# A change to a kernel

A Trainium2 kernel in raw Bass. Each change is traced through the code before it is run; then its result is given, and at the end why.

## The inputs

From the reference program:

~~~python
D_MODEL = 1024
BATCH = 1
SEQ = 128
DEPTH = 2
DEC_BATCH = 1
DEC_SEQ = 1024
PAST_LEN = 128
GRID_W = 64
Q_BLOCK = 128
ROPE_BASE = 10000.0
EPS = 1e-6
N_MIXERS = 4
GROUP_W = D_MODEL // N_MIXERS
D_MIX = N_MIXERS * GROUP_W
MLA_HEADS = 4
MLA_NOPE = 64
MLA_ROPE = 32
MLA_V = GROUP_W // MLA_HEADS
MLA_Q_RANK = D_MODEL // 4
MLA_KV_RANK = D_MODEL // 8
GQA_HEADS = 4
GQA_KV_HEADS = 2
GQA_HD = GROUP_W // GQA_HEADS
DIFF_HEADS = 4
DIFF_VD = GROUP_W // DIFF_HEADS
DIFF_HD = DIFF_VD // 2
HY_W = GROUP_W
HY_ORDER = 2
HY_CONV = 3
HY_EMB = 33
HY_BANDS = (HY_EMB - 1) // 2
HY_FFN = 64
HY_DECAY_MIN = 3.07
HY_DECAY_MAX = 15.35
SPLIT_SIZES = (MLA_Q_RANK, MLA_KV_RANK, MLA_ROPE, GROUP_W,
               GQA_HEADS * GQA_HD, GQA_KV_HEADS * GQA_HD, GQA_KV_HEADS * GQA_HD, GROUP_W,
               DIFF_HEADS * 2 * DIFF_HD, DIFF_HEADS * 2 * DIFF_HD, DIFF_HEADS * DIFF_VD, GROUP_W,
               3 * HY_W, GROUP_W)
P_IN = sum(SPLIT_SIZES)
~~~

The reference program's inputs, by name, type and shape:

~~~text
x_prompt: float32 [1, 128, 1024]
x_sample: float32 [1, 1024, 1024]
cache_mla_ckv: float32 [1, 2, 128, 128]
cache_mla_krope: float32 [1, 2, 128, 32]
cache_gqa_k: float32 [1, 2, 128, 2, 64]
cache_gqa_v: float32 [1, 2, 128, 2, 64]
cache_diff_k: float32 [1, 2, 128, 4, 64]
cache_diff_v: float32 [1, 2, 128, 4, 64]
c: float32 [1, 1024]
c_ctx: float32 [1024]
norm_pre: float32 [2, 1024]
norm_post: float32 [2, 1024]
ada_w: float32 [2, 1024, 3072]
ada_b: float32 [2, 3072]
w_in: float32 [2, 1024, 3488]
w_out: float32 [2, 1024, 1024]
mla_q_norm: float32 [2, 256]
mla_wq_b: float32 [2, 256, 384]
mla_kv_norm: float32 [2, 128]
mla_wkv_b: float32 [2, 128, 512]
gqa_q_norm: float32 [2, 64]
gqa_k_norm: float32 [2, 64]
diff_lq1: float32 [2, 32]
diff_lk1: float32 [2, 32]
diff_lq2: float32 [2, 32]
diff_lk2: float32 [2, 32]
diff_subln: float32 [2, 64]
hy_conv_w: float32 [2, 3, 768]
hy_conv_b: float32 [2, 768]
hy_fw1: float32 [2, 33, 64]
hy_fb1: float32 [2, 64]
hy_fw2: float32 [2, 64, 64]
hy_fb2: float32 [2, 64]
hy_fw3: float32 [2, 64, 1024]
hy_freq: float32 [2, 2, 64]
hy_decay: float32 [2, 256]
hy_bias: float32 [2, 2, 256]
~~~

## The kernel

This version passes the check below. Parts that the changes do not touch are left out, as marked.

~~~python
import math
from contextlib import ExitStack
import concourse.bass as bass
import numpy as np
from concourse import mybir
F32 = mybir.dt.float32
F32R = mybir.dt.float32r
ACT = mybir.ActivationFunctionType
ALU = mybir.AluOpType
AX = mybir.AxisListType
P = 128
D = 1024
# ... lines 13 to 102 left out
OUT_TILE = {"mla": 0, "gqa": 2, "diff0": 4, "diff1": 5, "hy": 6}
# ... lines 104 to 110 left out
UNITS = {g: [(n, i, ti) for n, (tiles, p) in enumerate(BLOCKS[g]) for i in range(2) for ti in range(len(tiles))]
# ... lines 112 to 126 left out
    return sum(pieces(grp, x) for x in range(u)) + j
# ... lines 128 to 131 left out
def due(grp, g):
    return [n for n in range(len(BLOCKS[grp])) if g == values_step(grp, n)]
def late(grp, g):
    return bool(due(grp, g))
def turn_bank(grp, u, j):
    if MAPS[grp] == 2:
        return (7, 6, 7)[j] if u % 2 else (6, 6, 7)[j]
    return (6, 7, 6)[j] if due(grp, u + 2) else (7, 6, 7)[j]
# ... lines 140 to 144 left out
def normed(g):
    return [b for b, (n0, n1) in enumerate(HEADS_NORMED) if g == 2 * (n1 - 1) + 4]
def tail_step(grp):
    return len(UNITS[grp]) + 6
# ... lines 149 to 176 left out
    def at(self, name, key=None, back=0):
        return self.raw(name), (self.known[1][name, self.layer - back, key] if self.known else 1)
# ... lines 179 to 221 left out
def program(nc, I, outs, known=None):
    with ExitStack() as ctx:
        ctx.enter_context(nc.allow_non_contiguous_dma(reason="a few short parameter columns"))
        S = Signals(nc, ctx, known)
# ... lines 226 to 245 left out
        def at(off, *shape, parts=P, base=0):
            v = R[base:base + parts, off:off + int(np.prod(shape))]
            if len(shape) == 1:
                return v
            g = "abcd"[:len(shape)]
            return v.rearrange(f"p ({' '.join(g)}) -> p {' '.join(g)}", **dict(zip(g, shape)))
# ... lines 252 to 476 left out
        def _(pe):
# ... lines 478 to 505 left out
            for l in S.layers():
# ... lines 507 to 713 left out
                def attention(grp):
                    units, steps = UNITS[grp], tail_step(grp)
                    turned_by = {}
                    for u in range(len(units)):
# ... lines 718 to 724 left out
                    def scores(x, chunk):
                        n, i, ti = units[x]
# ... lines 727 to 744 left out
                    def turn(u, j):
                        n = units[u][0]
# ... lines 747 to 757 left out
                    def values(n):
# ... lines 759 to 761 left out
                        for kt in kts:
                            if kt == kts[0]:
                                take_bank(7, S.at("read_out", (grp, n)))
# ... lines 765 to 791 left out
                    for g in range(steps):
                        burst, behind = due(grp, g), late(grp, g - 1)
                        new, old, last_turn = g < len(units), 0 <= g - 2 < len(units), 0 <= g - 3 < len(units)
# ... lines 795 to 807 left out
                        if g == len(units):
                            pe.wait_ge(*S.at("exps", (grp, g - 2)))
                            pe.wait_ge(*S.at("exps", (grp, g - 1)))
                        if grp == "mla" and g in (len(units), len(units) + 2):
                            weights("gqa")
                            project("gqa", "proj", (g - len(units)) // 2, "gqa", 0, 512, [(g - len(units)) // 2])
                        if grp == "gqa" and len(units) <= g < len(units) + 3:
                            weights("diff")
                            diff_project("diff0", g - len(units), [g - len(units)])
                def out_product(t, half):
# ... lines 818 to 820 left out
                    for b, (n0, _) in enumerate(HEADS_NORMED):
                        if t == n0 and half == 0:
                            pe.wait_ge(*S.at("normed", ("diff1", b)))
# ... lines 824 to 837 left out
                def diff_attention(grp):
                    units, steps = UNITS[grp], tail_step(grp)
# ... lines 840 to 844 left out
                    def scores(u, s):
                        n, i, _ = units[u]
# ... lines 847 to 853 left out
                    def turn(u, j):
                        if not (0 <= u < len(units) and j < pieces(grp, u)):
# ... lines 856 to 858 left out
                        kts = key_tiles(grp, units[u][0])[4 * j:4 * j + 4]
# ... lines 860 to 863 left out
                    def values(n, between):
                        kts = key_tiles(grp, n)
                        take_bank(7, S.at("read_out", (grp, n)))
# ... lines 867 to 891 left out
                    for g in range(steps):
# ... lines 893 to 896 left out
                        if g < len(units):
# ... lines 898 to 903 left out
                        for b in normed(g - 1):
# ... lines 905 to 908 left out
                        def next_scores():
                            if g + 1 < len(units):
# ... lines 911 to 914 left out
                        for n in due(grp, g):
                            values(n, next_scores)
                        if grp == "diff0" and g == len(units):
                            pe.wait_ge(*S.at("exps", (grp, 2 * g - 2)))
                            pe.wait_ge(*S.at("exps", (grp, 2 * g - 1)))
                        if grp == "diff0" and len(units) <= g < len(units) + 3:
                            diff_project("diff1", g - len(units), [g - len(units)])
# ... lines 922 to 1034 left out
        def _(act):
# ... lines 1036 to 1047 left out
            for l in S.layers():
# ... lines 1049 to 1169 left out
                def attention(grp):
                    units = UNITS[grp]
                    def exps(x):
                        n, i, ti = units[x]
# ... lines 1174 to 1179 left out
                        act.wait_ge(*S.at("maxima", (grp, x)))
# ... lines 1181 to 1184 left out
                    def take(u, j):
                        if not (0 <= u < len(units) and j < pieces(grp, u) and piece_engine(grp, u, j) == "scalar"):
                            return
                        n, number = units[u][0], piece_number(grp, u, j)
# ... lines 1189 to 1196 left out
                    for g in range(tail_step(grp)):
# ... lines 1198 to 1202 left out
                        if g < len(units):
# ... lines 1204 to 1220 left out
                def round_output(t):
                    for b, (n0, n1) in enumerate(HEADS_NORMED):
                        if n0 <= t < n1:
                            act.wait_ge(*S.at("normed", ("diff1", b)))
# ... lines 1225 to 1227 left out
                def diff_attention(grp):
                    units = UNITS[grp]
                    def exps(u, m):
                        x, parts = 2 * u + m, chunks(BLOCKS[grp][units[u][0]][0][0])
# ... lines 1232 to 1241 left out
                        act.wait_ge(*S.at("maxima", (grp, x)))
# ... lines 1243 to 1246 left out
                    def take(u, j):
                        if not (0 <= u < len(units) and j < pieces(grp, u)):
                            return
                        n, number = units[u][0], piece_number(grp, u, j)
# ... lines 1251 to 1269 left out
                    for g in range(tail_step(grp)):
# ... lines 1271 to 1274 left out
                        if g < len(units):
# ... lines 1276 to 1278 left out
                        for b in normed(g - 1):
# ... lines 1280 to 1282 left out
                        if g < len(units):
# ... lines 1284 to 1405 left out
        def _(v):
# ... lines 1407 to 1438 left out
            for l in S.layers():
# ... lines 1440 to 1651 left out
                def attention(grp):
                    units, tile0 = UNITS[grp], OUT_TILE[grp]
                    def maxima(x):
                        n, i, ti = units[x]
                        parts = chunks(BLOCKS[grp][n][0][ti])
                        nk, w, b0 = len(parts), parts[0][1], 3 * (x % 2)
                        v.wait_ge(*S.at("scores", (grp, x)))
                        nc.vector.tensor_reduce(st[:, 16 + x % 4:17 + x % 4],
                                                psum[:, 512 * b0:512 * (b0 + nk)].rearrange("p (c n) -> p c n", c=nk)[:, :, 0:w],
                                                AX.XY, ALU.max, negate=True).then_inc(*S.up("maxima", (grp, x)))
                    def take(u, j):
                        if not (0 <= u < len(units) and j < pieces(grp, u) and piece_engine(grp, u, j) == "vector"):
                            return
                        n, number = units[u][0], piece_number(grp, u, j)
# ... lines 1666 to 1679 left out
                    def finish(n):
                        tiles, p = BLOCKS[grp][n]
                        q0, nq = tiles[0] * P, P * len(tiles)
                        O, R = bank[7][:, 0:nq], bank[7][:, GW:GW + nq]
                        out = oT[:, tile0 + p, q0:q0 + nq]
                        v.wait_ge(*S.at("sums_spread", (grp, n)))
                        link(tt(at(OE, nq), O, out, ALU.mult))
                        nc.vector.scalar_tensor_tensor(out, at(OE, nq), 0.5, R, ALU.mult, ALU.mult
                                                       ).then_inc(*S.up("read_out", (grp, n)))
                    for g in range(tail_step(grp)):
                        if late(grp, g - 1):
                            take(g - 3, 1)
                        take(g - 3, 2)
                        if g < len(units):
                            maxima(g)
                        for n in due(grp, g):
                            finish(n)
                        if not late(grp, g):
                            take(g - 2, 1)
                        for n in range(len(BLOCKS[grp])):
                            if g == last_unit(grp, n) + 1:
                                inverse_sums(n)
                def out_norm(t):
                    c = 8 * (t % 2)
                    s = int(t == NT)
                    v.wait_ge(*S.at("out_squares", (t, 1)))
                    link(tt(st[:, c + 2:c + 3], st[:, c:c + 1], st[:, c + 1:c + 2], ALU.add))
                    rstd(("out", t), (st[:, c + 2:c + 3], D))
                    if t == 0:
                        v.wait_ge(*S.at("gate_rows_back"))
                    if t >= 2:
                        v.wait_ge(*S.at("x_updated", t - 2))
                    for half in range(2):
                        job = ("y", t, half)
                        nc.vector.scalar_tensor_tensor(at(YN + (t % 2) * D + half * 512, 512), B(job), st[:, c + 2:c + 3],
                                                       at(GR + s * D + half * 512, 512), ALU.mult, ALU.mult
                                                       ).then_inc(*K.drained(job))
                def weights_rest(half):
                    v.wait_ge(*S.at("w_high", (half, 1)))
                    v.wait_ge(*K.full(("y", 2, half)))
                    for part in range(2):
                        last = tt(w_low[2 * half + part][:, :, :], W[:, half, 4 * part:4 * part + 4, :],
                                  w_high[2 * half + part][:, :, :].bitcast(F32), ALU.subtract)
                    last.then_inc(*S.up("w_low", half))
                def output_rest(t):
                    v.wait_ge(*S.at("o_high", t))
                    if t >= 6:
                        v.wait_ge(*K.full(("y", t - 3, 1)))
                    tt(o_low[t % 3][:, :, :], oT[:, :, t * P:(t + 1) * P], o_high[t % 3][:, :, :].bitcast(F32), ALU.subtract
                       ).then_inc(*S.up("o_low", t))
                def diff_attention(grp):
                    units = UNITS[grp]
                    def maxima(u, m):
                        x, parts = 2 * u + m, chunks(BLOCKS[grp][units[u][0]][0][0])
                        nk, w, b0 = len(parts), parts[0][1], 3 * (x % 2)
                        v.wait_ge(*S.at("scores", (grp, x)))
                        nc.vector.tensor_reduce(st[:, 16 + x % 4:17 + x % 4],
                                                psum[:, 512 * b0:512 * (b0 + nk)].rearrange("p (c n) -> p c n", c=nk)[:, :, 0:w],
                                                AX.XY, ALU.max, negate=True).then_inc(*S.up("maxima", (grp, x)))
                    def mix(u):
                        w = P * len(key_tiles(grp, units[u][0]))
                        c = st[:, 64 + u % 2:65 + u % 2]
                        v.wait_ge(*S.at("mix_factor", (grp, u)))
                        p0, p1 = at(PROB[grp] + (u % 4) * 1152, w), at(PROB[grp] + (4 + u % 2) * 1152, w)
                        nc.vector.scalar_tensor_tensor(p0, p1, c, p0, ALU.mult, ALU.add).then_inc(*S.up("mixed", (grp, u)))
                    def read_out(n):
                        v.wait_ge(*S.at("values", (grp, n)))
                        nc.vector.tensor_copy(at(DD + n % 4 * P, P), bank[7][:, 0:P]).then_inc(*S.up("read_out", (grp, n)))
                    def squares(b):
                        n0, n1 = HEADS_NORMED[b]
                        nu, c, d = 2 * (n1 - n0), 24 + 2 * n0 % 16, at(DD, (n1 - n0) * P)
                        s0 = st[:, c:c + nu].unsqueeze(2).to_broadcast([P, nu, 64])
                        nc.vector.scalar_tensor_tensor(at(TH["diff"], nu, 64), s0, 64 * EPS, s0, ALU.mult, ALU.mult)
                        v.wait_ge(*S.at("read_out", (grp, n1 - 1)))
                        tt(at(DQ, (n1 - n0) * P), d, d, ALU.mult).then_inc(*S.up("head_squares", (grp, b)))
                    def head_norm(b):
                        n0, n1 = HEADS_NORMED[b]
                        nq = (n1 - n0) * P
                        out = oT[:, OUT_TILE[grp], n0 * P:n1 * P]
                        v.wait_ge(*S.at("head_roots", (grp, b)))
# ... lines 1760 to 1779 stand in the diff
                            output_rest(3)
                v.wait_ge(*S.at("mla_params"))
                v.wait_ge(*S.at("mla_gains"))
                def latent_turned(t):
                    job = ("cT", t)
                    v.wait_ge(*K.full(job))
                    if t >= 1:
                        v.wait_ge(*K.full(("kv", t - 1)))
                    if t == TT:
                        nc.vector.tensor_copy(at(CT + 2 * P, P), B(job)[:, 2 * P:3 * P]).then_inc(*K.drained(job))
                        return
                    for i in range(3):
                        last = nc.vector.tensor_scalar(at(CT + i * P, P), B(job)[:, i * P:(i + 1) * P], mg[:, i:i + 1],
                                                       None, ALU.mult)
                    last.then_inc(*K.drained(job))
                for i in range(TT + 3):
                    if 1 <= i <= TT:
                        latent_turned(i - 1)
                    if i < TT:
                        c, z = 4 * (i % 2), ZB + (i % 2) * WC
                        v.wait_ge(*S.at("latent_squares", i))
                        rstd(("latent", i), (st[:, c:c + 1], 256), (st[:, c + 1:c + 2], P))
                        link(nc.vector.tensor_scalar(at(z, GW), at(z, GW), st[:, c:c + 1], None, ALU.mult))
                        link(nc.vector.tensor_scalar(at(z + GW, P), at(z + GW, P), st[:, c + 1:c + 2], None, ALU.mult),
                             "latent", i)
                        if i < NT:
                            rope(at(z + 384, 1, 32), 1, 32, i, ("k_roped", i), ROPE_MLA, ROT_MLA)
                        else:
                            tt(at(CKVOUT, P), at(z + GW, P), at(KVGAIN, P), ALU.mult).then_inc(*S.up("state_ready", "mla"))
                    if i == TT:
                        nc.vector.memset(st[:, 73:74], 0.0).then_inc(*S.up("latent", TT))
                    if i == TT + 1:
                        latent_turned(TT)
                    if 2 <= i <= TT + 2:
                        t = i - 2
                        job = ("kT", t)
                        kt = CACHE if t == TT else key_tile(t)
                        if t < TT:
                            v.wait_ge(*S.at("q_high", t))
                            q = slice(t * P, (t + 1) * P)
                            nc.vector.scalar_tensor_tensor(
                                q_low[0:96, :, q], B(("qT", t), parts=96).rearrange("p (h n) -> p h n", h=MLA_HEADS),
                                DK["mla"] ** -0.5, q_parts[0:96, :, q].bitcast(F32), ALU.mult, ALU.subtract
                            ).then_inc(*K.drained(("qT", t)))
                        v.wait_ge(*S.at("k_high", t))
                        ks = slice(kt * P, (kt + 1) * P)
                        tt(k_low[0:96, :, ks], B(job, parts=96).rearrange("p (h n) -> p h n", h=MLA_HEADS),
                           k_parts[0:96, :, ks].bitcast(F32), ALU.subtract).then_inc(*K.drained(job))
                    if 1 <= i <= TT:
                        t = i - 1
                        v.wait_ge(*K.emptied(("q", t)))
                        if t < NT:
                            rope(at(QS, MLA_HEADS, 96)[:, :, 64:96], MLA_HEADS, 32, t, ("q_roped", t), ROPE_MLA, ROT_MLA)
                        else:
                            nc.vector.memset(st[:, 72:73], 0.0).then_inc(*S.up("q_roped", t))
                attention("mla")
                stage_end(v)
                def split(grp, t, x, q, k):
                    sp_t = split_buf[:, (t % 2) * 896:(t % 2) * 896 + SPLIT_W[grp]]
                    if t >= 2:
                        v.wait_ge(*K.full(("kT", grp, t - 2)))
                    n = 64 if grp == "gqa" else 32
                    if grp == "gqa":
                        qd = sp_t[:, 0:512].rearrange("p (a b n) -> p a b n", a=4, b=2)
                        kd = sp_t[:, 512:896].rearrange("p (a b n) -> p a b n", a=2, b=3)
                        qh, ql = qd[:, :, 0, :], qd[:, :, 1, :]
                    else:
                        qd = sp_t[:, 0:384].rearrange("p (a b n) -> p a b n", a=4, b=3)
                        kd = sp_t[:, 384:768].rearrange("p (a b n) -> p a b n", a=4, b=3)
                        qh, ql = qd[:, :, 0, :], qd[:, :, 1, :]
                    nk = kd.shape[1]
                    scale = DK[grp] ** -0.5
                    if q is not None:
                        nc.vector.tensor_scalar(qh, q, scale, None, ALU.mult)
                        if grp != "gqa":
                            nc.vector.tensor_scalar(qd[:, :, 2, :], q, scale, None, ALU.mult)
                    nc.vector.tensor_copy(kd[:, :, 1, :], k)
                    link(nc.vector.tensor_copy(kd[:, :, 0, :], k))
                    if q is not None:
                        nc.vector.scalar_tensor_tensor(ql, q, scale, qh.bitcast(F32), ALU.mult, ALU.subtract)
# ... lines 1860 to 2095 left out
~~~

## The check

Each version is built for the chip and then run in the instruction-level simulator with its race detector on. The run must end, and the outputs must be finite and agree with the reference within bounds. A version can fail by a data race, a semaphore race, a deadlock, NaN or inf, wrong values, a read of memory that it has not written, or a refusal by the build. The simulator fills memory that was never written with NaN and refuses most reads of bytes that still belong to an earlier tile.

## Change 1, to the kernel above

~~~diff
--- before.py
+++ after.py
@@ -1760,20 +1760,26 @@
                         link(tt(at(DD, nq), at(DD, nq), at(DQ, nq), ALU.mult))
                         nc.vector.scalar_tensor_tensor(out, at(DD, nq), gcol[:, :], out, ALU.mult, ALU.mult
                                                        ).then_inc(*S.up("normed", (grp, b)))
-                    for g in range(tail_step(grp)):
-                        if g < len(units):
-                            maxima(g, 0)
-                            maxima(g, 1)
-                        if 0 <= g - 1 < len(units):
-                            mix(g - 1)
-                        for b in normed(g - 2):
-                            head_norm(b)
+                    def read_outs(g):
                         for n in due(grp, g):
                             if n >= 4 and n % 4 == 0:
                                 v.wait_ge(*S.at("normed", (grp, n // 4 - 1)))
                             read_out(n)
                         for b in normed(g):
                             squares(b)
+                    for g in range(tail_step(grp)):
+                        if g < len(units):
+                            maxima(g, 0)
+                        if g <= len(units):
+                            read_outs(g - 1)
+                        if g < len(units):
+                            maxima(g, 1)
+                        if 0 <= g - 1 < len(units):
+                            mix(g - 1)
+                        for b in normed(g - 2):
+                            head_norm(b)
+                        if g >= len(units):
+                            read_outs(g)
                         if grp == "diff1" and g in (20, 22):
                             out_norm((g - 20) // 2)
                         if grp == "diff1" and g == 22:
~~~

### Trace

1. The hunks, in order.
   a. The read-out code becomes `read_outs(g)`: for `due(grp, g)` an optional wait on `normed`, then `read_out(n)` (bank 7 to `DD + n % 4 * P`, signal `read_out`); for `normed(g)`, `squares(b)` (writes `TH["diff"]` and `DQ`, signal `head_squares`).
   b. `read_outs(g - 1)` is called under `g <= len(units)`, between `maxima(g, 0)` and `maxima(g, 1)`.
   c. `mix(g - 1)` and `head_norm(b)` keep their places after the maxima.
   d. `read_outs(g)` is called under `g >= len(units)`. No address, shape or operand changes.

2. Is every step read out exactly once? The constants `g in (20, 22)` and NT/TT usage fit nine blocks, so 18 units and tail 24. The first call covers arguments -1 to 17, the second 18 to 23. Argument -1 gives nothing: `normed` needs `2 * (n1 - 1) + 4`, at least 4, and no values step can precede the first unit. At trip 18 the calls are `read_outs(17)` then `read_outs(18)`. The same argument holds for any length, so the counts of both signals are unchanged.

3. Does a same-engine wait now precede its producer? `read_out(n)` for `n % 4 == 0` waits on `normed` of `n // 4 - 1`. Taking groups of four, as `DD + n % 4 * P` implies, block 3 ends at step 10, so `squares(0)` runs at trip 11 and `head_norm(0)` at trip 12. Block 4 is due at step 12 and is read at trip 13, after that norm. Block 7 ends at step 18: `squares(1)` at trip 18, `head_norm(1)` at trip 20, then `read_outs(20)` on the same trip, placed after `head_norm`. In general a squares step G below 18 runs at G+1 and its norm at G+2. Each wait has its producer ahead of it.

4. Can the tensor queue deadlock against `maxima(g, 0)` now standing ahead of the read-out? The dangerous cycle is: tensor work waits for `read_out(n)` to take bank 7, while scores for `(g, 0)` stand behind it. On a step with a due block the tensor queue runs `values(n, next_scores)`, and `next_scores` acts when `g + 1 < len(units)`. Its body is left out, but its name and guard place next-unit scores inside `values`. For block 3, step 10, unit 11's scores are issued during `values(3, ...)`, ahead of any later bank-7 taker. `maxima(11, 0)` can then finish, and `read_out(3)` follows. At step 17 there is no next unit, and trip 18 has no maxima. The cycle needs a due step without early scores, which the printed call excludes if the body does what its name says.

5. Could those early scores need something behind the read-out? Scores x=22 reuse banks 0–2 last held by x=20. Their release needs `exps` of x=20, which waits on `maxima` x=20, the first item of trip 10. That lies ahead of `read_outs(10)` in the vector queue. Closed as far as printed.

6. Does the delayed `squares` block another queue? Scalar work at `normed(g - 1)` stands after the first `if g < len(units)` block and before the second. At step 11 this gives x=22 exps, head roots, then presumably x=23 exps. The vector order is maxima x=22, squares, maxima x=23, which fits. The tensor queue also has `normed(g - 1)` work at step 11, before `values`. It may wait on `head_squares`; that needs only maxima x=22, whose scores were issued at step 10. Putting squares before `maxima(g, 1)` avoids a wait behind the second maxima.

7. Are memory hazards opened? Bank 7 is read later, but its next `values` uses `take_bank(7, S.at("read_out", (grp, n)))`. The turn's taking lines are left out. `maxima` reads banks 0–5, so no bank is shared. `DD` is guarded by the `normed` wait. `DQ` and `TH["diff"]` are rewritten only after the previous group's `head_norm`, by step 3.

8. Do the statistic columns survive? `squares(0)` reads columns 24 to 31 at trip 11 instead of 10. By `24 + 2 * n0 % 16`, these columns are used again only from unit 16 on, whose exponentials wait on maxima issued after trip 11. For the same-engine read-after-write, `squares` still contains `v.wait_ge(*S.at("read_out", (grp, n1 - 1)))` before it reads `DD`; the Trainium skill (VectorE: DVE Perf Modes) names a semaphore as one of the cures for a stale read there. `mix` touches other buffers and keeps its `mix_factor` wait.

9. Is the tail altered? From trip 19, maxima are absent and the order is mix, head norms, read-outs, then `out_norm`, as before. No signal used there moved past its consumer.

10. No fault follows from the printed lines. The riskiest access is the bank-7 read behind `maxima(g, 0)`; `values(n, next_scores)` closes its possible cycle, with the helper's unseen body as the remaining doubt. The forecast is a pass.

Verdict before the run: it passes the check (chance of passing: 86 in 100).

### Result

The version passed the check. It also gave the right result on a Trainium2 chip.

## Why change 1 passed

A near version deadlocked:

~~~text
DeadlockException: Deadlock detected!
simulate(): machine quiescent with 10 timeline(s) still parked — deadlock:
  Core 0: DVE waits for SP, SP waits for PE, PE waits for DVE.
  Core 0: DVE is stuck at I-18604 (TensorScalarPtr, kernel.py:1714): gate_rows_back (Sem142) is 0 and must be >= 16. SP I-221 (DMACopy, kernel.py:312) would add 16, but SP is stuck at it; 1 more instruction would add to it.
  Core 0: SP is stuck at I-221 (DMACopy, kernel.py:312): squares_summed (Sem141) is 5 and must be >= 6. PE I-6228 (Matmult, kernel.py:483) would add 1, but comes 2 instructions after I-6226, where PE is stuck; 6 more instructions would add to it.
[cut]
~~~

From that version to this one:

~~~diff
--- before.py
+++ after.py
@@ -1761,13 +1761,16 @@
                         nc.vector.scalar_tensor_tensor(out, at(DD, nq), gcol[:, :], out, ALU.mult, ALU.mult
                                                        ).then_inc(*S.up("normed", (grp, b)))
+                    def read_outs(g):
+                        for n in due(grp, g):
+                            if n >= 4 and n % 4 == 0:
+                                v.wait_ge(*S.at("normed", (grp, n // 4 - 1)))
+                            read_out(n)
+                        for b in normed(g):
+                            squares(b)
                     for g in range(tail_step(grp)):
                         if g < len(units):
                             maxima(g, 0)
-                        for n in due(grp, g - 1):
-                            if n >= 4 and n % 4 == 0:
-                                v.wait_ge(*S.at("normed", (grp, n // 4 - 1)))
-                            read_out(n)
-                        for b in normed(g - 1):
-                            squares(b)
+                        if g <= len(units):
+                            read_outs(g - 1)
                         if g < len(units):
                             maxima(g, 1)
@@ -1776,4 +1779,6 @@
                         for b in normed(g - 2):
                             head_norm(b)
+                        if g >= len(units):
+                            read_outs(g)
                         if grp == "diff1" and g in (20, 22):
                             out_norm((g - 20) // 2)
~~~

The easiest place to break is the tail of the `diff1` vector queue. There `out_norm(0)` runs at trip 20 and waits on `gate_rows_back`. The line that keeps it safe is `if g >= len(units): read_outs(g)`, placed before `out_norm`. Taking 18 units, and block 8 due at step 20, `read_out(8)` and `squares(2)` are issued at trip 20, after `head_norm(1)` and ahead of that wait.

The near version used `due(grp, g - 1)` and `normed(g - 1)` on every trip, so the same work came at trip 21, behind `out_norm(0)`. Its message shows the cycle: DVE needs `gate_rows_back` at 16 and has 0. SP I-221, which would add 16, needs `squares_summed` at 6 and has 5. PE I-6228 would add 1 but stands behind I-6226, where PE waits for DVE. The message as printed does not name PE's semaphore; likely it is `head_squares` or `read_out` of that last block.

The rule comes from the code and the message: on an in-order queue, a producer another engine needs must be issued before a wait that depends on work standing behind that need on that engine. Before the tail, the one-trip delay is harmless in this run: no `out_norm` wait stands there, and the scores that `maxima(g, 0)` waits for are issued during `values(n, next_scores)`, ahead of any later bank-7 taker. The chip result was right too.

The trace in hindsight. Step 9 decided the tail: read-outs stay ahead of `out_norm`, "as before". It did not follow the cycle through `gate_rows_back`, and step 10 ranked bank 7 as riskiest instead. Step 9 is also loose where it lists mix from trip 19: by `if 0 <= g - 1 < len(units)`, with 18 units the last mix is at trip 18. Its conclusion does not depend on this.

Step 6 is false where it says `head_squares` "needs only maxima x=22": `squares(0)` also follows `read_out(3)`, which waits on `values`. If block 3 is due at step 10, those values are already issued, so its conclusion stands.

Step 2's nine blocks, step 3's due steps, step 4's body of `next_scores`, step 5's bank release, step 6's scalar order, step 7's turns and step 8's exponential columns rested on left-out lines or a guess. The pass settles that no deadlock or detected race arose from them in simulation; it does not prove each assumed step.

To carry over. When work on an in-order engine queue is delayed by one loop trip, check the tail trips for a wait, such as `gate_rows_back` in `out_norm(0)`, that the delayed work now stands behind. Follow that wait through the other engines to see whether it needs that work.
